# Rework of the QKV phase: smaller key scratch in DRAM, weight staging in spare activation slots, different DMA queues, and a new order of normalisation, modulation and projection tiles

A Trainium2 kernel in Tile, reviewed for correctness before it was run.

## The reference

~~~python
import math
import jax, jax.numpy as jnp
from jax import lax
import numpy as np
D_MODEL = 1024
BATCH = 1
SEQ = 2048
DEPTH = 1
N_MIXERS = 2
EPS = 1e-6
ATT_Q_HEADS = 16
ATT_KV_HEADS = 4
ATT_GROUP = ATT_Q_HEADS // ATT_KV_HEADS
ATT_HEAD_DIM = 64
WINDOW = 128
ATT_BLOCK = 128
REL_BUCKETS = 32
REL_MAX_DIST = 128
RET_HEADS = 4
RET_QK_DIM = D_MODEL // RET_HEADS
RET_V_DIM = 2 * RET_QK_DIM
RET_CHUNK = 128
ROPE_BASE = 10000.0
FFN_HIDDEN = -(-8 * D_MODEL // (3 * 256)) * 256
kernel_name = 'hybrid_swa_sink_retention_encoder'
def rmsnorm(x, g):
    xf = x.astype(jnp.float32)
    y = xf * lax.rsqrt(jnp.mean(xf * xf, axis=-1, keepdims=True) + EPS)
    return (y * g.astype(jnp.float32)).astype(x.dtype)
def t5_bucket(rel):
    nb = REL_BUCKETS // 2
    ret = jnp.where(rel > 0, nb, 0)
    n = jnp.abs(rel)
    max_exact = nb // 2
    nf = jnp.maximum(n, 1).astype(jnp.float32)
    large = max_exact + (jnp.log(nf / max_exact) / math.log(REL_MAX_DIST / max_exact)
                         * (nb - max_exact)).astype(jnp.int32)
    large = jnp.minimum(large, nb - 1)
    return ret + jnp.where(n < max_exact, n, large)
def windowed_gqa_sink(h, w_qkv, w_o, sink, rel_bias):
    B, S, _ = h.shape
    L = ATT_BLOCK
    nb = S // L
    dh = ATT_HEAD_DIM
    qkv = h @ w_qkv
    q, k, v = jnp.split(qkv, [ATT_Q_HEADS * dh, (ATT_Q_HEADS + ATT_KV_HEADS) * dh], axis=-1)
    q = q.reshape(B, nb, L, ATT_KV_HEADS, ATT_GROUP, dh)
    pad = ((0, 0), (L, L), (0, 0), (0, 0))
    kp = jnp.pad(k.reshape(B, S, ATT_KV_HEADS, dh), pad).reshape(B, nb + 2, L, ATT_KV_HEADS, dh)
    vp = jnp.pad(v.reshape(B, S, ATT_KV_HEADS, dh), pad).reshape(B, nb + 2, L, ATT_KV_HEADS, dh)
    k_band = jnp.concatenate([kp[:, :-2], kp[:, 1:-1], kp[:, 2:]], axis=2)
    v_band = jnp.concatenate([vp[:, :-2], vp[:, 1:-1], vp[:, 2:]], axis=2)
    scores = jnp.einsum('bnqhgd,bnkhd->bnhgqk', q, k_band).astype(jnp.float32) * (dh ** -0.5)
    t = jnp.arange(L, dtype=jnp.int32)
    j = jnp.arange(3 * L, dtype=jnp.int32)
    rel = j[None, :] - L - t[:, None]
    bias = rel_bias.astype(jnp.float32)[t5_bucket(rel)]
    bias = jnp.transpose(bias, (2, 0, 1)).reshape(ATT_KV_HEADS, ATT_GROUP, L, 3 * L)
    in_win = jnp.abs(rel) <= WINDOW
    k_abs = jnp.arange(nb, dtype=jnp.int32)[:, None] * L - L + j[None, :]
    in_range = (k_abs >= 0) & (k_abs < S)
    mask = in_win[None] & in_range[:, None, :]
    logits = jnp.where(mask[None, :, None, None], scores + bias[None, None], jnp.float32(-1e30))
    sink_l = jnp.broadcast_to(sink.astype(jnp.float32).reshape(1, 1, ATT_KV_HEADS, ATT_GROUP, 1, 1),
                              logits.shape[:-1] + (1,))
    p = jax.nn.softmax(jnp.concatenate([logits, sink_l], axis=-1), axis=-1)[..., :-1]
    out = jnp.einsum('bnhgqk,bnkhd->bnqhgd', p.astype(v_band.dtype), v_band)
    return out.reshape(B, S, ATT_Q_HEADS * dh) @ w_o
def rotary(x):
    S, d = x.shape[1], x.shape[-1]
    inv = ROPE_BASE ** (-jnp.arange(0, d, 2, dtype=jnp.float32) / d)
    ang = jnp.arange(S, dtype=jnp.float32)[:, None] * inv[None]
    cos = jnp.cos(ang)[None, :, None, :]
    sin = jnp.sin(ang)[None, :, None, :]
    xf = x.astype(jnp.float32)
    x1, x2 = xf[..., : d // 2], xf[..., d // 2:]
    return jnp.concatenate([x1 * cos - x2 * sin, x1 * sin + x2 * cos], axis=-1).astype(x.dtype)
def retention_chunkwise(q, k, v, log_gamma, include_diag):
    B, S, H, dk = q.shape
    dv = v.shape[-1]
    L = RET_CHUNK
    C = S // L
    idx = jnp.arange(L, dtype=jnp.float32)
    diff = idx[:, None] - idx[None, :]
    keep = (diff >= 0) if include_diag else (diff > 0)
    decay_intra = jnp.where(keep[None], jnp.exp(log_gamma[:, None, None] * jnp.maximum(diff, 0.0)[None]), 0.0)
    xi = jnp.exp(log_gamma[:, None] * (idx + 1.0)[None])[None, :, :, None]
    zeta = jnp.exp(log_gamma[:, None] * (L - 1.0 - idx)[None])[None, :, :, None]
    chunk_decay = jnp.exp(log_gamma * L)[None, :, None, None]
    def to_chunks(a):
        return a.reshape(B, C, L, H, a.shape[-1]).transpose(1, 0, 3, 2, 4).astype(jnp.float32)
    def step(state, inp):
        qi, ki, vi = inp
        s = jnp.einsum('bhld,bhmd->bhlm', qi, ki) * decay_intra[None]
        inner = jnp.einsum('bhlm,bhme->bhle', s, vi)
        cross = jnp.einsum('bhld,bhde->bhle', qi * xi, state)
        new_state = state * chunk_decay + jnp.einsum('bhmd,bhme->bhde', ki * zeta, vi)
        return new_state, inner + cross
    state0 = jnp.zeros((B, H, dk, dv), jnp.float32)
    _, out = lax.scan(step, state0, (to_chunks(q), to_chunks(k), to_chunks(v)))
    return out.transpose(1, 0, 3, 2, 4).reshape(B, S, H, dv)
def bidir_retention(h, w_in, w_o, decay_logit_fwd, decay_logit_bwd):
    B, S, _ = h.shape
    H, dk, dv = RET_HEADS, RET_QK_DIM, RET_V_DIM
    proj = h @ w_in
    q, k, v, g = jnp.split(proj, [H * dk, 2 * H * dk, 2 * H * dk + H * dv], axis=-1)
    q = rotary(q.reshape(B, S, H, dk))
    k = rotary(k.reshape(B, S, H, dk) * (dk ** -0.5))
    v = v.reshape(B, S, H, dv)
    lg_f = jax.nn.log_sigmoid(decay_logit_fwd.astype(jnp.float32))
    lg_b = jax.nn.log_sigmoid(decay_logit_bwd.astype(jnp.float32))
    y_f = retention_chunkwise(q, k, v, lg_f, True)
    y_b = retention_chunkwise(q[:, ::-1], k[:, ::-1], v[:, ::-1], lg_b, False)[:, ::-1]
    y = y_f + y_b
    y = y * lax.rsqrt(jnp.mean(y * y, axis=-1, keepdims=True) + EPS)
    y = y.reshape(B, S, H * dv).astype(h.dtype)
    return (jax.nn.silu(g) * y) @ w_o
def swiglu(h, w_in, w_out):
    a, b = jnp.split(h @ w_in, 2, axis=-1)
    return (jax.nn.silu(a) * b) @ w_out
def setup_inputs(seed: int = 0) -> dict:
    key = jax.random.key(seed)
    ks = jax.random.split(key, 20)
    D = D_MODEL
    n_att = (DEPTH + N_MIXERS - 1) // N_MIXERS
    n_ret = DEPTH // N_MIXERS
    f32 = jnp.float32
    def w(k, shape, fan_in, scale=1.0):
        return jax.random.normal(k, shape, f32) * (scale * fan_in ** -0.5)
    att_qkv_w = (ATT_Q_HEADS + 2 * ATT_KV_HEADS) * ATT_HEAD_DIM
    ret_in_w = 2 * RET_HEADS * RET_QK_DIM + 2 * RET_HEADS * RET_V_DIM
    gam = 1.0 - np.exp(np.linspace(math.log(1 / 32), math.log(1 / 512), RET_HEADS))
    base_logit = jnp.asarray(np.log(gam / (1.0 - gam)), f32)
    return {
        'x': jax.random.normal(ks[0], (BATCH, SEQ, D), f32),
        'c': jax.random.normal(ks[1], (BATCH, D), f32),
        'rel_bias': jax.random.normal(ks[2], (REL_BUCKETS, ATT_Q_HEADS), f32) * 0.5,
        'att_w_qkv': w(ks[3], (n_att, D, att_qkv_w), D),
        'att_w_o': w(ks[4], (n_att, ATT_Q_HEADS * ATT_HEAD_DIM, D), ATT_Q_HEADS * ATT_HEAD_DIM),
        'att_sink': jax.random.normal(ks[5], (n_att, ATT_Q_HEADS), f32),
        'ret_w_in': w(ks[6], (n_ret, D, ret_in_w), D),
        'ret_w_o': w(ks[7], (n_ret, RET_HEADS * RET_V_DIM, D), RET_HEADS * RET_V_DIM),
        'ret_decay_fwd': base_logit[None] + 0.1 * jax.random.normal(ks[8], (n_ret, RET_HEADS), f32),
        'ret_decay_bwd': base_logit[None] + 0.1 * jax.random.normal(ks[9], (n_ret, RET_HEADS), f32),
        'ada_w': w(ks[10], (DEPTH, D, 6 * D), D, 0.5),
        'ada_b': 0.02 * jax.random.normal(ks[11], (DEPTH, 6 * D), f32),
        'mix_norm_pre': 1.0 + 0.05 * jax.random.normal(ks[12], (DEPTH, D), f32),
        'mix_norm_post': 1.0 + 0.05 * jax.random.normal(ks[13], (DEPTH, D), f32),
        'ffn_norm_pre': 1.0 + 0.05 * jax.random.normal(ks[14], (DEPTH, D), f32),
        'ffn_norm_post': 1.0 + 0.05 * jax.random.normal(ks[15], (DEPTH, D), f32),
        'ffn_w_in': w(ks[16], (DEPTH, D, 2 * FFN_HIDDEN), D),
        'ffn_w_out': w(ks[17], (DEPTH, FFN_HIDDEN, D), FFN_HIDDEN),
    }
def reference(x, c, rel_bias, att_w_qkv, att_w_o, att_sink, ret_w_in, ret_w_o,
              ret_decay_fwd, ret_decay_bwd, ada_w, ada_b, mix_norm_pre, mix_norm_post,
              ffn_norm_pre, ffn_norm_post, ffn_w_in, ffn_w_out):
    c_act = jax.nn.silu(c)
    for i in range(DEPTH):
        mod = (c_act @ ada_w[i] + ada_b[i])[:, None, :]
        sh1, sc1, g1, sh2, sc2, g2 = jnp.split(mod, 6, axis=-1)
        h = rmsnorm(x, mix_norm_pre[i]) * (1.0 + sc1) + sh1
        j = i // N_MIXERS
        if i % N_MIXERS == 0:
            y = windowed_gqa_sink(h, att_w_qkv[j], att_w_o[j], att_sink[j], rel_bias)
        else:
            y = bidir_retention(h, ret_w_in[j], ret_w_o[j], ret_decay_fwd[j], ret_decay_bwd[j])
        x = x + g1 * rmsnorm(y, mix_norm_post[i])
        h = rmsnorm(x, ffn_norm_pre[i]) * (1.0 + sc2) + sh2
        y = swiglu(h, ffn_w_in[i], ffn_w_out[i])
        x = x + g2 * rmsnorm(y, ffn_norm_post[i])
    return x
_drawn_inputs = setup_inputs
def setup_inputs(seed=0):
    import zlib
    import numpy as np
    out = dict(_drawn_inputs(seed))
    spreads = {}
    factors = {'att_sink': 8.0,
     'mix_norm_pre': 4.959,
     'mix_norm_post': 3.444,
     'ffn_norm_pre': 3.089,
     'ffn_norm_post': 4.093}
    for name, (base, spread) in spreads.items():
        noise = np.random.default_rng([zlib.crc32(name.encode()), seed]).standard_normal(out[name].shape)
        drawn = base * np.exp(spread * noise) if base else spread * noise
        out[name] = __import__('jax').numpy.asarray(drawn.astype(out[name].dtype))
    for name, factor in factors.items():
        out[name] = (out[name] * factor).astype(out[name].dtype)
    return out
~~~

## The kernel before

This version passed the check below.

Parts that the change does not touch are left out, as marked.

~~~python
from contextlib import ExitStack
import numpy as np
import concourse.bass as bass
import concourse.tile as tile
from concourse import mybir
from concourse._compat import with_exitstack
from concourse.masks import make_identity
F32 = mybir.dt.float32
F32R = mybir.dt.float32r
AF = mybir.ActivationFunctionType
ALU = mybir.AluOpType
PSUM = bass.MemoryType.PSUM
DRAM = bass.MemoryType.DRAM
P = 128
S = 2048
D = 1024
KT = D // P
CH = 512
NCH = S // CH
NB = S // P
JB = CH // P
HEADS = 16
KVH = 4
GRP = 4
DH = 64
WIN = 128
QKV_N = (HEADS + 2 * KVH) * DH
NQ = QKV_N // P
HID = 2816
HT = HID // P
HALF = 1024
CPH = HALF // CH
EPS = 1e-6
RLEN = 4 * P - 1
NBUCK = 32
QW = P // GRP
KEYS = 2 * WIN + QW
PRW = 3 * P + 1
ROWS = (0, 2, 1, 3)
NORD = [8, 9, 0, 1, 2, 3, 4, 10, 11, 5, 6, 7]
WAVE = 7
C1 = WAVE * P
C2 = QKV_N - C1
FILL = 17.9
LAG = 2
SLACK = 2
HOLD = 1
PARTS = ((2, 3, 3, 3), (3, 3, 3, 2))
LAST = (1, 3)
SPLIT = ((1, 0), (1, 1), (1, 2), (1, 3))
MD = max(max(p) for p in PARTS)
OPERANDS = ("b11", "t2", "b21", "t3", "t1", "t4", "b22")
# ... lines 53 to 55 left out
def encoder_layer(ctx, tc, a):
# ... lines 57 to 59 left out
    def open_pool(stack, name, bufs=1, side="left", space=None):
        kw = {"space": space} if space is not None else {"side": side}
        return stack.enter_context(tc.tile_pool(name=name, bufs=bufs, reuse_waits="tile", **kw) if space is not DRAM
                                   else tc.tile_pool(name=name, bufs=bufs, space=DRAM))
    const = open_pool(ctx, "const")
    dram = open_pool(ctx, "dram", space=DRAM)
    q_d = [[dram.tile([P, JB * GRP, P], F32, name=f"q_d{c}_{g}") for g in range(KVH)] for c in range(NCH)]
    k_d = [[dram.tile([P, 2, CH], F32, name=f"k_d{c}_{g}") for g in range(KVH)] for c in range(NCH)]
    v_d = [[dram.tile([P, JB, P], F32, name=f"v_d{c}_{g}") for g in range(KVH)] for c in range(NCH)]
    o_d = [[dram.tile([P, KT, P], F32, name=f"o_d{c}_{b}") for b in range(JB)] for c in range(NCH)]
    x1_d = [[dram.tile([P, D], F32, name=f"x1_d{c}_{b}") for b in range(JB)] for c in range(NCH)]
    n_d = [dram.tile([JB, P, D], F32, name=f"n_d{c}") for c in range(CPH)]
    part_of = [[(p, k) for p, m in enumerate(PARTS[i]) for k in range(m)] for i in range(S // HALF)]
    g_d = [[{n: dram.tile([P, 2 if (i, part_of[i][j][0]) in SPLIT else 1, CH], F32, name=f"g_d{i}_{j}_{n}") for n in OPERANDS + ("b12",)}
            for j in range(HT // 2)] for i in range(S // HALF)]
    row_d = [dram.tile([KT, P], F32, name=f"row_d{i}") for i in range(3)]
    hd_d = [[{n: dram.tile([P, CH], F32, name=f"hd_d{i}_{j}_{n}") for n in OPERANDS if n[0] == "t"}
             for j in range(KT // 2)] for i in range(S // HALF)]
    h2_d = [dram.tile([P, KT, CH], F32, name=f"h2_d{c}") for c in range(NCH)]
    tab_d = dram.tile([HEADS, RLEN], F32, name="tab_d")
    mod = const.tile([P, 48], F32, name="mod")
    adab = const.tile([P, 48], F32, name="adab")
    gains = const.tile([P, 4, KT], F32, name="gains")
    nsink = const.tile([P, KVH], F32, name="nsink")
    ones = const.tile([P, P], F32R, name="ones")
    ident = const.tile([P, P], F32, name="ident")
    epsc = const.tile([P, 1], F32, name="epsc")
    coef = const.tile([P, 4, KT], F32, name="coef")
# ... lines 88 to 91 left out
    def rstd_of(alloc, psp, ptag, acc, tag, r=None, direct=False):
        sums = acc if isinstance(acc, list) else [acc]
        n = sums[0].shape[1]
        ps = psp.tile([P, CH], F32, tag=ptag, name=f"nst{tag}")[:, :n]
        if direct or len(sums) > 1:
            for i, sq in enumerate(sums):
                newest["sums"] = pe.matmul(ps, f(ones), sq, start=i == 0, stop=i == len(sums) - 1).ins
        else:
            halves = ev.tile([P, 2, CH], F32R, tag="e", name=f"nhl{tag}")
            hi, lo = halves[:, 0], halves[:, 1]
            dve.tensor_copy(hi, acc)
            dve.tensor_tensor(lo, acc, f(hi), ALU.subtract)
            pe.matmul(ps, ones, hi, start=True, stop=False)
            pe.matmul(ps, ones, lo, start=False, stop=True)
# ... lines 106 to 110 left out
        act.activation(t, r, AF.Square)
        dve.scalar_tensor_tensor(t, ps, EPS, t, ALU.add, ALU.mult)
        dve.tensor_scalar(t, t, -0.5, 1.5, ALU.mult, ALU.add)
        newest["norm"] = dve.tensor_tensor(r, r, t, ALU.mult).ins
        return r
    def rot(pl, tag, bufs):
        return lambda name: pl.tile([P, CH], F32, tag=tag, name=name, bufs=bufs)
# ... lines 118 to 121 left out
    def split(hi, lo, src, eng):
        act.copy(hi, src)
        return eng.tensor_tensor(lo, src, f(hi), ALU.subtract).ins
    oend = ExitStack()
    com = ExitStack()
    xs = open_pool(oend, "xs", 8)
    hs = open_pool(oend, "hs", 12)
    op = open_pool(oend, "op", 2)
    ev = open_pool(com, "ev", 2)
    squared = op.tile([P, 4, CH], F32, tag="o", name="squared")
    normed = op.tile([P, 4, CH], F32, tag="o", name="normed")
# ... lines 133 to 136 left out
    class Chunk:
        def __init__(self, c):
            self.c, self.hh = c, [None] * KT
            self.xt = [xs.tile([P, CH], F32, tag="x", name=f"x{c}_{k}") for k in range(KT)]
            for k in range(KT):
                sp.dma_start(self.xt[k], a["xT"][c, :, k, :])
        def squares(self, engs=(pool, dve)):
            c = self.c
            acc = normed[:, 2]
            for k in range(KT):
                if k == 0:
                    act.activation(acc, self.xt[k], AF.Square)
                else:
                    sq = square_at()
                    act.activation(sq, self.xt[k], AF.Square)
                    engs[k % 2].tensor_tensor(acc, acc, sq, ALU.add)
            self.acc = acc
        def squares0(self):
            sq = [ev.tile([P, GRP, CH], F32, tag="eq", name=f"nsq0_{i}", bufs=2) for i in range(2)]
            sq = [sq[k // GRP][:, k % GRP] for k in range(KT)]
            for k in range(KT):
                act.activation(sq[k], self.xt[k], AF.Square)
                if k % 2:
                    dve.tensor_tensor(sq[k - 1], sq[k - 1], sq[k], ALU.add)
            self.acc = sq[::2]
        def norm(self, psp, ptag):
            self.r = rstd_of(lambda name: square_at(), psp, ptag, self.acc, f"a{self.c}", normed[:, 3])
        def h(self, k):
            return self.scale(k), self.halves(k)
# ... lines 166 to 168 left out
        def halves(self, k):
            xt, c = self.xt[k], self.c
            pair = hs.tile([P, 2, CH], F32R, tag="h", name=f"h{c}_{k}")
            hi, lo = pair[:, 0], pair[:, 1]
            self.hh[k] = (hi, lo)
            act.activation(hi, xt, AF.Identity, bias=mod[:, k:k + 1])
            return dve.scalar_tensor_tensor(lo, xt, mod[:, k:k + 1], f(hi), ALU.add, ALU.subtract).ins
    pairs = {}
    def evac(c, n, ps, psp, ptag):
        if n < KT:
            g, e = n // 2, n % 2
            if (c, g) not in pairs:
                pairs[c, g] = ev.tile([P, 2, JB * GRP, 2, QW], F32R, tag="eq", name=f"eq{c}_{g}", bufs=2)
            t = pairs[c, g]
            hi, lo = (t[:, i, :, e, :].rearrange("p (b s) r -> p b s r", b=JB) for i in range(2))
            src = ps.rearrange("p (b t) -> p b t", t=P)[:, :, ::-1].rearrange("p b (s r) -> p b s r", r=QW)
            act.activation(hi, src, AF.Copy, scale=DH ** -0.5)
            newest["evac"] = dve.scalar_tensor_tensor(lo, src, DH ** -0.5, f(hi), ALU.mult, ALU.subtract).ins
            pairs[c, g, e] = True
            if (c, g, 1 - e) in pairs:
                for j in range(2):
                    for i in range(2):
                        (act if c < 2 else sp).dma_start(q_d[c][g][i * DH:(i + 1) * DH, :, 2 * j * QW:2 * (j + 1) * QW],
                                     f(t[j * DH:(j + 1) * DH, i]).rearrange("p b e r -> p b (e r)"))
            return
        t = ev.tile([P, 2, CH], F32R, tag="e", name=f"e{c}_{n}")
        if n < KT + 2:
            split(t[:, 0], t[:, 1], ps, dve)
            for j in range(2):
                for d in range(2):
                    sp.dma_start(k_d[c][2 * (n - KT) + j][d * DH:(d + 1) * DH], f(t[j * DH:(j + 1) * DH]))
        else:
            vt = ev.tile([P, CH], F32, tag="vt", name=f"vt{c}_{n}", bufs=1)
            act.copy(vt, ps)
            pv = psp.tile([P, CH], F32, tag=ptag, name=f"pvt{c}_{n}")
# ... lines 204 to 211 left out
    with ExitStack() as pa:
        w1 = open_pool(pa, "w1", side="right")
        wave = ExitStack()
        raws = open_pool(wave, "raws0", 14, side="right")
        psA = open_pool(pa, "psA", 8, space=PSUM)
        still = ev.tile([P, CH], F32, tag="vt", name="still", bufs=1).bitcast(F32R)
        dve.memset(f(still), 0.0)
        unread = psA.tile([P, CH], F32, tag="mm", name="unread")
# ... lines 220 to 223 left out
        cs = raws.tile([P, D], F32, tag="raw", name="cs")[:KT, :P]
        act.dma_start(cs, a["c"].rearrange("b (k p) -> (b k) p", p=P))
        silu = act.activation(cs, cs, AF.Silu).ins
        with tc.issue_after(silu):
            act.dma_start(row_d[2], cs)
        tc.keep_in_program_order(act.preload_act_table_set("natural_log_exp_and_others"))
        ch0 = Chunk(0)
        for i in range(2):
            pc = psA.tile([P, CH], F32, tag="mm", name=f"pcb{i}")
# ... lines 233 to 238 left out
                act.copy(cb[:, :CH], pc)
        sp.dma_start(adab, a["ada_b"])
        sp.dma_start(gains, a["gains"])
        def ada_load(t, pl):
            w = pl.tile([P, D], F32, tag="raw", name=f"ada{t}")
            sp.dma_start(w, a["ada_w"][t])
            return t, w
        def ada_reduce(t, w):
            dve.tensor_tensor_reduce(w, w, cb, 1.0, adab[:, t:t + 1], ALU.mult, ALU.add, mod[:, t:t + 1])
        wres = {}
        def w_piece(k, i):
            pl, lo_c, n = (w2, C1, C2) if i else (w1, 0, C1)
            w = raws.tile([P, D], F32, tag="raw", name=f"wqkv{k}_{i}")
            sp.dma_start(w[:, :n], a["w_qkv"][k, :, lo_c:lo_c + n])
            t = pl.tile([P, 2, n], F32R, name=f"w{i}_{k}")
            newest["split"] = split(t[:, 0], t[:, 1], w[:, :n], (dve, pool)[i])
            for j in range(n // P):
                wres[k, NORD[lo_c // P + j]] = (t[:, 0, j * P:(j + 1) * P], t[:, 1, j * P:(j + 1) * P])
            if i:
                wres[k, "v"] = (t[:, 0, :2 * P], t[:, 1, :2 * P])
        with tc.issue_after(silu):
            ch0.squares0()
        ch0.norm(psA, "mm")
        with tc.issue_after(newest["sums"]):
            keep_busy(24)
        steps = []
        pss = {n: psA.tile([P, CH], F32, tag="mm", name=f"psq0_{n}") for n in NORD[:WAVE]}
        for k in range(KT):
            with tc.issue_after(steps[max(k - 2, 0)][0]) if k >= 1 else ExitStack():
                ada_reduce(*ada_load(8 + k, raws))
                ada_reduce(*ada_load(k, raws))
                w_piece(k, 0)
            dve.scalar_tensor_tensor(coef[:, 0, k:k + 1], mod[:, 8 + k:9 + k], 1.0, gains[:, 0, k:k + 1],
                                     ALU.add, ALU.mult)
            with tc.issue_after(steps[k - 2][1]) if k >= 2 else ExitStack():
                steps.append(ch0.h(k))
            for n in NORD[:WAVE]:
                three(pss[n], wres[k, n], ch0.hh[k], k == 0, k == KT - 1)
        for n in NORD[:WAVE]:
            evac(0, n, pss[n], psA, "mm")
        wave.close()
        raws = open_pool(pa, "raws", 4, side="right")
        w2 = open_pool(pa, "w2", side="right")
        for k in range(KT):
            w_piece(k, 1)
        ch1 = Chunk(1)
        ch1.squares()
        vt = {}
        def v_tile(ch, i):
            c = ch.c
            ps = psA.tile([P, CH], F32, tag="mm", name=f"psv{c}_{i}")
# ... lines 290 to 294 left out
            if i == 0:
                vt[c] = [ev.tile([P, 2, CH], F32R, tag="e", name=f"e{c}_v{m}").rearrange("p a b -> p (a b)")
# ... lines 297 to 305 left out
        def qkv_tile(ch, n):
            if n >= KT + 2:
                return v_tile(ch, n - KT - 2)
            ps = psA.tile([P, CH], F32, tag="mm", name=f"psq{ch.c}_{n}")
            for k in range(KT):
                three(ps, wres[k, n], ch.hh[k], k == 0, k == KT - 1)
            evac(ch.c, n, ps, psA, "mm")
        waiting, left = [], list(range(2 * KT, 5 * KT))
        def late_ada(n, keep):
            with tc.issue_after(newest["norm"]):
                while len(waiting) > keep:
                    ada_reduce(*waiting.pop(0))
            for _ in range(min(n, len(left))):
                waiting.append(ada_load(left.pop(0), raws))
        for i, n in enumerate(NORD[WAVE:]):
            qkv_tile(ch0, n)
            if i == 1:
                ch1.norm(psA, "mm")
            if i >= 1:
                ch1.h(2 * i - 2)
                ch1.h(2 * i - 1)
            if i >= 2:
                late_ada(min(i - 1, 2), 2)
        for i, n in enumerate(NORD[WAVE:] + NORD[:WAVE]):
            qkv_tile(ch1, n)
            late_ada(2, 2 if left else 0)
            if i == 0:
                ch2 = Chunk(2)
                ch2.squares()
            if i == 5:
                ch2.norm(psA, "mm")
            if 7 <= i < 11:
                ch2.h(2 * i - 14)
                ch2.h(2 * i - 13)
            if i == 0:
                with tc.issue_after(newest["split"]):
                    for r, h in enumerate(ROWS):
                        pool.dma_start(nsink[r * QW:(r + 1) * QW],
                                       bass.AP(tensor=a["sink"].tensor, offset=a["sink"].offset + h, ap=[[0, QW], [GRP, KVH]]))
                pool.tensor_scalar(nsink, nsink, -1.0, 1.0, ALU.mult, ALU.mult)
                rb = ev.tile([NBUCK + 1, HEADS], F32, tag="rb", name="rb", bufs=1)
                oh = ev.tile([P, CH], F32, tag="vt", name="oh", bufs=1)[:NBUCK + 1, :RLEN]
                tb = oh[:HEADS]
                pool.memset(rb, 1.0)
                with tc.issue_after(newest["split"]):
                    pool.dma_start(rb[:NBUCK], a["rel_bias"])
                    pool.dma_start(oh, a["onehot"])
                pst = psA.tile([P, CH], F32, tag="mm", name="pst")
                pe.matmul(pst[:HEADS, :RLEN], rb, oh, start=True, stop=True)
                act.copy(tb, pst[:HEADS, :RLEN])
                sp.dma_start(tab_d, tb)
    att = ExitStack()
    qkv = open_pool(att, "qkv", 2, side="right")
    bp = open_pool(att, "bp", side="right")
    sm = open_pool(att, "sm", 4, side="right")
    pp = open_pool(att, "pp", side="right")
    ptp = open_pool(att, "ptp", 4, side="right")
    ob = open_pool(att, "ob", 2, side="right")
    wsr = open_pool(com, "wsr", 2)
    ws = open_pool(com, "ws", 2)
    ada_late = open_pool(com, "adal", 2)
    psf = ExitStack()
    psF = open_pool(psf, "psF", 2, space=PSUM)
    psS = open_pool(att, "psS", 2, space=PSUM)
# ... lines 370 to 372 left out
    def load_bias(g):
        bt = bp.tile([P, KEYS], F32, name=f"bias{g}")
        t0 = tab_d[g * GRP:(g + 1) * GRP]
        for i, h in enumerate(ROWS):
            sp.dma_start(bt[i * QW:(i + 1) * QW], bass.AP(tensor=t0.tensor, offset=t0.offset + h * RLEN + 3 * QW,
                                                          ap=[[1, QW], [1, KEYS]]))
        bias[g] = bt
    probs = [pp.tile([P, GRP, PRW], F32, name=f"pr_{i}") for i in range(LAG + 1)]
# ... lines 381 to 386 left out
    def load_qkv(c, g):
        q = qkv.tile([P, JB * GRP, P], F32R, tag="q", name=f"q{c}_{g}")
        sp.dma_start(f(q), q_d[c][g])
        kk = qkv.tile([P, 2, 6 * P], F32R, tag="k", name=f"k{c}_{g}")
        v = qkv.tile([P, 6, P], F32R, tag="v", name=f"v{c}_{g}")
        if c > 0:
            sp.dma_start(f(kk[:, :, :P]), k_d[c - 1][g][:, :, CH - P:])
            sp.dma_start(f(v[:, 0]), v_d[c - 1][g][:, JB - 1])
        sp.dma_start(f(kk[:, :, P:P + CH]), k_d[c][g])
        sp.dma_start(f(v[:, 1:1 + JB]), v_d[c][g])
        if c < NCH - 1:
            sp.dma_start(f(kk[:, :, P + CH:]), k_d[c + 1][g][:, :, :P])
            sp.dma_start(f(v[:, 1 + JB]), v_d[c + 1][g][:, 0])
        loaded[c, g] = (q, kk, v)
    class Unit:
        def __init__(self, c, g, jb):
# ... lines 403 to 408 left out
        def scores(self):
            g, jb, u, j0, j1 = self.g, self.jb, self.u, self.j0, self.j1
            q, kk, _ = loaded[self.c, g]
            pr = probs[(KVH * JB * self.c + JB * g + jb) % len(probs)]
            nm = sm.tile([P, GRP], F32, tag="nm", name=f"nm{u}")
            rs = sm.tile([P, GRP], F32, tag="rs", name=f"rs{u}")
            starts = [P - QW * (i + 1) for i in range(GRP)]
            spans = [(max(s, j0 * P), min(s + KEYS, j1 * P)) for s in starts]
            sinks = ends_of(pr, spans[0][1], PRW + spans[1][1] - spans[0][1], GRP)
            pool.tensor_scalar(sinks, nsink[:, g:g + 1].to_broadcast([P, GRP]), 1.0, 1.0, ALU.mult, ALU.mult)
            for i, (lo, hi) in enumerate(spans):
                n = hi - lo
                ps = psS.tile([P, CH], F32, tag="s", name=f"s{u}_{i}")
                qs = q[:, jb * GRP + i, :]
                for e in range(2):
                    m = pe.matmul(ps[:, :n], qs, kk[:, e, jb * P + lo:jb * P + hi], start=e == 0, stop=e == 1)
                    if i == e == 0:
                        self.first = m.ins
                dve.tensor_tensor_reduce(pr[:, i, lo:hi], ps[:, :n], bias[g][:, lo - starts[i]:hi - starts[i]], -1.0,
                                         nsink[:, g:g + 1], ALU.add, ALU.min, nm[:, i:i + 1])
                act.activation(pr[:, i, lo:hi + 1], pr[:, i, lo:hi + 1], AF.Exp, bias=nm[:, i:i + 1], scale=-1.0,
                               accum_out=rs[:, i:i + 1])
            dve.reciprocal(rs, rs)
            for i, (lo, hi) in enumerate(spans):
                pool.tensor_scalar(pr[:, i, lo:hi], pr[:, i, lo:hi], rs[:, i:i + 1], 1.0, ALU.mult, ALU.mult)
            if j1 == 3:
                pool.memset(ends_of(pr, PRW + spans[1][1], PRW - QW, GRP - 1), 0.0)
            self.pr = pr
        def values(self):
            c, g, jb, u, j0, j1, pr = self.c, self.g, self.jb, self.u, self.j0, self.j1, self.pr
            v = loaded[c, g][2]
            po = psV.tile([P, CH], F32, tag="o", name=f"o{u}")
            for jj in range(j0, j1):
                pt = psT.tile([P, CH], F32, tag="t", name=f"t{u}_{jj}")
                for i in range(GRP):
                    pe.transpose(pt[:, i * P:(i + 1) * P], pr[:, i, jj * P:(jj + 1) * P], ident)
                phi = ptp.tile([P, CH], F32R, tag="phi", name=f"phi{u}_{jj}")
                plo = ptp.tile([P, CH], F32R, tag="plo", name=f"plo{u}_{jj}")
# ... lines 447 to 450 left out
            low = ob.tile([DH, CH], F32, tag="low", name=f"low{u}")
            of = ob.tile([DH, GRP, P], F32, tag="of", name=f"of{u}")
            act.copy(low, po[DH:, :])
            dve.tensor_tensor(of[:, :, ::-1].rearrange("p h (i r) -> p h i r", r=QW),
                              po[:DH, :].rearrange("p (i h r) -> p h i r", h=GRP, r=QW),
                              low.rearrange("p (i h r) -> p h i r", h=GRP, r=QW), ALU.add)
            sp.dma_start(o_d[c][jb][:, 2 * g:2 * g + 2].rearrange("(e d) i t -> d e (i t)", e=2),
                         of.rearrange("d (e i) t -> d e (i t)", e=2))
    def fill_qkv(ch, nxt):
        for i, n in enumerate([8, 9, 10, 11] + list(range(8))):
            ni = NORD.index(n)
            raw = wsr.tile([P, KT, P], F32, tag="raw", name=f"wsr{ch.c}_{n}")
            newest["wsr"] = sp.dma_start(raw, a["w_qkv"][:, :, ni * P:(ni + 1) * P].rearrange("k p c -> p k c")).ins
            w = ws.tile([P, 2, KT, P], F32R, tag="w", name=f"ws{ch.c}_{n}", bufs=2)
            split(w[:, 0], w[:, 1], raw, pool)
            ps = psF.tile([P, CH], F32, tag="mm", name=f"psq{ch.c}_{n}")
            for k in range(KT):
# ... lines 468 to 472 left out
            if nxt is not None:
                if i == 0:
                    with tc.issue_after(newest["wsr"]):
                        nxt = nxt()
                elif i == 1:
                    nxt.squares()
                elif i == 3:
                    nxt.norm(psF, "mm")
                elif i >= 4:
                    with tc.issue_after(newest["evac"]):
                        nxt.scale(i - 4)
                        if i >= 8:
# ... lines 485 to 494 left out
    def rstd_col(pl, ss, tag):
        v, r, t = (pl.tile([P, 1], F32, tag=n, name=f"{n}{tag}", bufs=3) for n in ("v", "r", "t"))
        if len(ss) == 2:
            dve.scalar_tensor_tensor(v, ss[0], EPS, ss[1], ALU.add, ALU.add)
        else:
            dve.tensor_scalar(v, ss[0], EPS, None, ALU.add)
        act.activation(r, v, AF.Ln)
        act.activation(r, r, AF.Exp, scale=-0.5)
        dve.scalar_tensor_tensor(t, r, v, r, ALU.mult, ALU.mult)
        dve.tensor_scalar(t, t, -0.5, 1.5, ALU.mult, ALU.add)
        dve.tensor_tensor(r, r, t, ALU.mult)
        return r
    class TokenBlock:
        def __init__(self, c, b, apart=False, lo=pool, late=False):
            self.late = late
            self.c, self.b, self.u = c, b, f"{c}_{b}"
            if apart:
                t = [nq.tile([P, D], F32, tag="n", name=f"ol{self.u}_{i}", bufs=5).bitcast(F32R) for i in range(2)]
            else:
                t = op.tile([P, 2, D], F32R, tag="o", name=f"ol{self.u}")
# ... lines 515 to 518 left out
        def begin(self):
            self.x = (xq if self.late else yq).tile([P, D], F32, tag="x", name=f"xr{self.u}", bufs=2)
            sp.dma_start(self.x, a["x"][self.c, self.b])
            self.z = yq.tile([P, D], F32, tag="z", name=f"z{self.u}", bufs=3)
            self.ss = yq.tile([P, 3], F32, tag="ss", name=f"so{self.u}", bufs=3)
# ... lines 524 to 529 left out
        def evac(self, ps, i):
            if i == 0:
                self.begin()
            sq = yq.tile([P, CH], F32, tag="sq", name=f"ysq{self.u}_{i}", bufs=1)
            act.activation(sq, ps, AF.Square, scale=D ** -0.5, accum_out=self.ss[:, i:i + 1])
            dve.tensor_tensor(self.z[:, i * CH:(i + 1) * CH], ps, g1row[:, i * CH:(i + 1) * CH], ALU.mult)
        def ends(self):
            c, b, z, ss = self.c, self.b, self.z, self.ss
            r = rstd_col(yq, (ss[:, :1], ss[:, 1:2]), f"o{self.u}")
            dve.scalar_tensor_tensor(z, z, r, self.x, ALU.mult, ALU.add)
            act.activation(self.x, z, AF.Square, scale=D ** -0.5, accum_out=ss[:, 2:])
            act.dma_start(x1_d[c][b], z)
            r = rstd_col(yq, (ss[:, 2:],), f"x{self.u}")
            if c < CPH:
                self.n = nq.tile([P, D], F32, tag="n", name=f"n{self.u}", bufs=5)
# ... lines 545 to 548 left out
        def fill(self, hold=None, between=None):
            for i in range(2):
                ps = psF.tile([P, CH], F32, tag="mm", name=f"py{self.u}_{i}")
                for k in range(KT):
                    while hold is not None and hold() is None:
                        yield None
                    with tc.issue_after(hold()) if hold is not None and i == k == 0 else ExitStack():
                        self.product(ps, i, k)
                    yield 3
# ... lines 558 to 561 left out
    def turned(src, c, k, alloc):
        ps = psF.tile([P, CH], F32, tag="mm", name=f"ph{c}_{k}")
# ... lines 564 to 569 left out
    def fillers_qkv():
        box = {}
        def third():
            box[3] = Chunk(3)
            return box[3]
        yield from fill_qkv(ch2, third)
        yield from fill_qkv(box[3], None)
    def differences(b11, b12, b21, b22, give, engs=(pool, dve)):
# ... lines 578 to 594 left out
    def turns(c, blocks):
        for k0 in range(0, KT, 2):
            hs_ = [turned(lambda b: blocks[b].n[:, k * P:(k + 1) * P], c, k,
                          lambda name: nq.tile([P, CH], F32, tag="h", name=name, bufs=4)) for k in (k0, k0 + 1)]
            if c % CPH:
                pair_steps(c, k0, hs_, lambda name: nq.tile([P, CH], F32, tag="f", name=name, bufs=2), (pool, pool))
            yield 4
    def fillers_o():
        before = None
        for c in range(NCH - 1):
            while done < (c + 1) * KVH * JB:
                yield None
            blocks = []
            for b in range(JB):
                blocks.append(TokenBlock(c, b))
                yield from blocks[b].fill((lambda: units[-1].first) if c == NCH - 2 and b >= JB - HOLD else None, before)
            before = turns(c, blocks) if c < CPH else None
        for x in final:
            yield from x.fill()
    def proj_raw(i, m):
        raw = ada_late.tile([P, D], F32, tag="raw", name=f"wor{i}_{m}").rearrange("p (e c) -> p e c", e=2)
        sp.dma_start(raw, a["w_o"][2 * m:2 * m + 2, :, i * CH:(i + 1) * CH].rearrange("e p c -> p e c"))
        return i, m, raw
    def proj_split(i, m, raw):
        for e in range(2):
            if i == 0 and m < 2:
                w = [xs.tile([P, CH], F32, tag="x", name=f"wo{i}_{m}_{e}_{j}").bitcast(F32R) for j in range(2)]
            else:
                w = hs.tile([P, 2, CH], F32R, tag="h", name=f"wo{i}_{m}_{e}")
                w = [w[:, 0], w[:, 1]]
            split(*w, raw[:, e], (dve, pool)[e])
            wo_s[i, 2 * m + e] = w
    def output_weights():
        raws_ = [proj_raw(0, 0), proj_raw(0, 1)]
        yield
        for i in range(4):
            proj_split(*raws_.pop(0))
            if i < 2:
                raws_.append(proj_raw(0, 2 + i))
            yield
    class Budget:
        def __init__(self, gen):
            self.gen, self.due = gen, 0.0
        def pull(self, t, behind=None):
            self.due += t
            with tc.issue_after(behind) if behind is not None else ExitStack():
                self.run()
        def run(self):
            while self.gen is not None and self.due > 0:
                try:
                    t = next(self.gen)
# ... lines 646 to 651 left out
        def drain(self):
            self.pull(1e9)
    units = [Unit(c, g, jb) for c in range(NCH) for g in range(KVH) for jb in range(JB)]
    half, done = len(units) // 2, 0
    load_qkv(0, 0)
    load_bias(0)
    attn = ExitStack()
    wo_s, final = {}, []
    def filling():
        nonlocal yq, nq, g1row
        yield from fillers_qkv()
        dve.tensor_tensor(coef[:, 1, :], mod[:, 16:24], gains[:, 1, :], ALU.mult)
        dve.scalar_tensor_tensor(coef[:, 2, :], mod[:, 32:40], 1.0, gains[:, 2, :], ALU.add, ALU.mult)
        raws_ = [proj_raw(1, m) for m in range(2)]
        for m in range(2, 4):
            proj_split(*raws_.pop(0))
            raws_.append(proj_raw(1, m))
        for x in raws_:
            proj_split(*x)
# ... lines 671 to 673 left out
        g1row = yq.tile([P, D], F32, name="g1row")
        make_row(coef[:, 1, :], g1row, yq.tile([P, CH], F32, tag="sq", name="growt0", bufs=1), 0,
                 psF.tile([P, CH], F32, tag="mm", name="pgrow0"))
# ... lines 677 to 679 left out
    weights = output_weights()
    for i, un in enumerate(units):
        un.scores()
        if i < KVH - 1:
            load_bias(i + 1)
        if un.jb == 0 and i + JB < len(units):
            nx = units[i + JB]
            load_qkv(nx.c, nx.g)
        if 22 <= i < half:
            next(weights, None)
        if i >= LAG:
            units[i - LAG].values()
            done = i - LAG + 1
        if i >= len(units) - LAG:
            final.append(TokenBlock(NCH - 1, len(final), True))
        fill.pull(FILL, units[max(i - SLACK, 0)].first)
    for un in units[-LAG:]:
# ... lines 697 to 699 left out
    attn.close()
    ffn = ExitStack()
    st0 = ExitStack()
    wi = [open_pool(ffn, "wi0", side="right"), None]
    ww = [open_pool(ffn, "ww0", side="right"), None]
    hA = open_pool(ffn, "hA", KT // 2, side="right")
    b21p = open_pool(ffn, "b21", KT // 2, side="right")
    xq = open_pool(st0, "xq", side="right")
    wbufs = (7, 7)
    psc = ExitStack()
    psC = open_pool(psc, "psC", 6, space=PSUM)
    K2 = KT // 2
    def temp(name, tag="t", bufs=None):
        return tmp.tile([P, CH], F32, tag=tag, name=name, bufs=bufs)
    def last_blocks(bs):
        blocks = [TokenBlock(NCH - 1, b, late=True) for b in bs]
        for x in blocks:
            for i in range(2):
                ps = psC.tile([P, CH], F32, tag="p", name=f"py{x.u}_{i}")
# ... lines 719 to 722 left out
    class Operands:
# ... lines 724 to 726 left out
        def slot(self, n, k):
            pl = hA if n in ("b11", "t2") else b21p if n == "b21" else t3p if n in ("t3", "t1") else hB
            t = pl.tile([P, 2, CH], F32R, tag=n, name=f"h{n}{self.u}_{k}")
            self.ops[n][k] = (t[:, 0], t[:, 1])
# ... lines 731 to 739 left out
    class Block:
        STEPS = tuple(zip(("a11", "s2", "a12", "s3", "s1", "a22", "s4"), OPERANDS))
        def __init__(self, ops, i, u, wa, wb):
            self.ops, self.u, m = ops, u, ops.m
            pl = wi[(i + 1) % 2 if i or ops.u != "0" else 0]
            raw = pl.tile([P, 2, 2 * m, P], F32, tag="raw", name=f"wir{u}")
# ... lines 746 to 748 left out
            sm_ = {n: pl.tile([P, m, P], F32, tag=n, name=f"{n}_{u}", bufs=1) for n in ("s1", "s2", "s4")}
# ... lines 750 to 756 left out
            for e, (n, _) in enumerate(self.STEPS):
                side = int(e >= 3 and ww[1] is not None)
                w = ww[side].tile([P, 2, m, P], F32R, tag="w", bufs=wbufs[side], name=f"w{n}_{u}")
                split(w[:, 0], w[:, 1], src[n], dve)
                self.w[n] = w
        def step(self, i):
            an, bn = self.STEPS[i]
            w, h, m = self.w[an], self.ops.ops[bn], self.ops.m
            ps = psC.tile([P, CH], F32, tag="p", name=f"pc{i}_{self.u}")
# ... lines 766 to 846 left out
    def first_weights():
        raws, m = [], PARTS[0][0]
        for k in range(m):
            raws.append([hA.tile([P, 2, CH], F32R, tag="b11", name=f"wr0_{k}_{e}") for e in range(2)])
# ... lines 851 to 853 left out
        for k in range(m):
            a11, a12, a21, a22 = [f(raws[k][e])[:, i] for i in range(2) for e in range(2)]
            s1 = f(hA.tile([P, 2, CH], F32R, tag="t2", name=f"ws0_{k}"))[:, 0]
# ... lines 857 to 860 left out
        for i in range(2):
            for k in range(m):
                t = b21p.tile([P, 2, CH], F32R, tag="b21", name=f"g0_{i}_{k}")
# ... lines 864 to 867 left out
        for i, n in enumerate(("a12", "s1", "a11")):
            for k, src in enumerate(first_src):
                t = t3p.tile([P, 2, CH], F32R, tag="t3" if i < 2 else "t1", name=f"wo0_{n}_{k}")
# ... lines 871 to 878 left out
    def late_h():
        todo = [(c, k) for c in range(CPH, NCH) for k in range(KT)]
        got = {}
        def fetch():
            if todo:
                c, k = todo.pop(0)
                n = got[c, k] = cbp.tile([P, CH], F32, tag="cb", name=f"ln{c}_{k}", bufs=2)
# ... lines 886 to 924 left out
    def gate():
        for i in range(2):
            cb = cbp.tile([P, CH], F32, tag="cb", name=f"cb{i}", bufs=2)
# ... lines 928 to 951 left out
    PRODUCTS = (("a12", "b21", "a", (0, 0)), ("s1", "t1", "b", (1, 1)), ("a11", "b11", "a", (0, 0)), ("s2", "t2", "a", (0, 1)),
                ("s3", "t3", "a", (1, 1)), ("a22", "t4", "a", (1, 0)), ("s4", "b22", "b", (0, 1)))
    FRESH = 3
    PLAIN = (("a11", "b11"), ("a12", "b21"), ("a21", "b12"), ("a22", "b22"))
    WB, GB = 11, 12
# ... lines 957 to 968 left out
    class Weights:
        def __init__(self):
            self.at, self.n, self.src, self.w = 3, len(first_w), first_src, first_w
        def load(self, hf, p):
            self.src = []
            for k in range(PARTS[hf][p]):
                u = f"{hf}_{p}_{k}"
                j = sum(PARTS[hf][:p]) + k
                raw = rp.tile([P, 2, 2, CH], F32, tag=f"raw{k}", name=f"wr{u}")
# ... lines 978 to 982 left out
                s1 = rp.tile([P, CH], F32, tag=f"s{k}", name=f"ws{u}")
# ... lines 984 to 986 left out
        def put(self, n=1):
            for _ in range(n):
# ... lines 989 to 995 left out
                for k, src in enumerate(self.src):
                    t = wo.tile([P, 2, CH], F32R, tag=f"w{self.n % WB}", name=f"wo{hf}_{p}_{name}_{k}")
# ... lines 998 to 1004 left out
    class Grams:
        def __init__(self):
            self.at, self.n, self.g = 2, len(first_g), first_g
        def load(self, n=1):
            for _ in range(n):
# ... lines 1010 to 1013 left out
                for k in range(PARTS[hf][p]):
                    d = g_d[hf][sum(PARTS[hf][:p]) + k][names((hf, p), i)[1]]
                    t = gp.tile([P, 2, CH], F32R, tag=f"g{self.n % GB}", name=f"g{hf}_{p}_{i}_{k}")
# ... lines 1017 to 1025 left out
    def product(hf, p, i, b):
        m = PARTS[hf][p]
        _, _, tag, at = PRODUCTS[i]
        if i < FRESH:
            bank[tag, b] = psO.tile([P, CH], F32, tag=tag, name=f"po{hf}_{p}_{i}_{b}")
# ... lines 1031 to 1040 left out
        else:
            pl = (zC if at[0] else zB) if hf else zA
            y = z[hf, b, at] = pl.tile([P, CH], F32, tag=f"z{at[0]}{at[1]}", name=f"z{hf}_{b}_{at[0]}{at[1]}", bufs=JB)
            act.copy(y, ps)
    grow = zB.tile([P, D], F32, name="grow")
    def plain(j, b):
        hf, p = LAST
        for i in range(2):
            ps = psO.tile([P, CH], F32, tag="ab"[i], name=f"pl{j}_{b}_{i}")
# ... lines 1050 to 1059 left out
    def finish(hf, j, b):
        c = hf * CPH + j
        x1 = yp.tile([P, D], F32, tag="x1", name=f"x1_{c}_{b}", bufs=4)
# ... lines 1063 to 1065 left out
        ss = yp.tile([P, 2], F32, tag="ss", name=f"ss{c}_{b}", bufs=3)
        ys = [z[hf, b, (i, j)] for i in range(2)]
        for i in range(2):
            sq = yp.tile([P, CH], F32, tag="sq", name=f"sq{c}_{b}_{i}", bufs=2)
# ... lines 1070 to 1093 left out
    for hf, p in parts[:-1]:
# ... lines 1095 to 1104 left out
        if (hf, p) == (0, 0):
            with tc.issue_after(latest[0]):
                make_row(coef[:, 3, :], grow, yp.tile([P, CH], F32, tag="sq", name="growt1", bufs=2), 1,
                         psO.tile([P, CH], F32, tag="a", name="pgrow1"))
# ... lines 1109 to 1131 left out
def kernel(x, c, rel_bias, att_w_qkv, att_w_o, att_sink, ret_w_in, ret_w_o, ret_decay_fwd, ret_decay_bwd,
# ... lines 1133 to 1157 left out
    aps = {k: nc.dram_tensor(k, v.shape, F32, kind="ExternalInput").ap() for k, v in arrays.items()}
    aps["out"] = nc.dram_tensor("out", (NCH, JB, P, D), F32, kind="ExternalOutput").ap()
# ... lines 1160 to 1165 left out
~~~

## The change

The change shortens the first phase of the encoder layer. Keys are stored once in DRAM and duplicated across the two partition halves on load. Half of the second weight piece is prefetched into idle `hs` slots, and the late `ada_w` loads move to the GpSimd queue. The statistics of chunk 1 start one tile earlier, chunk 0's squares are summed further before the ones-matmul, and chunk 1 walks its tiles in plain `NORD` order.

~~~diff
--- before.py
+++ after.py
@@ -63,9 +63,9 @@
                                    else tc.tile_pool(name=name, bufs=bufs, space=DRAM))
     const = open_pool(ctx, "const")
     dram = open_pool(ctx, "dram", space=DRAM)
     q_d = [[dram.tile([P, JB * GRP, P], F32, name=f"q_d{c}_{g}") for g in range(KVH)] for c in range(NCH)]
-    k_d = [[dram.tile([P, 2, CH], F32, name=f"k_d{c}_{g}") for g in range(KVH)] for c in range(NCH)]
+    k_d = [[dram.tile([DH, 2, CH], F32, name=f"k_d{c}_{g}") for g in range(KVH)] for c in range(NCH)]
     v_d = [[dram.tile([P, JB, P], F32, name=f"v_d{c}_{g}") for g in range(KVH)] for c in range(NCH)]
     o_d = [[dram.tile([P, KT, P], F32, name=f"o_d{c}_{b}") for b in range(JB)] for c in range(NCH)]
     x1_d = [[dram.tile([P, D], F32, name=f"x1_d{c}_{b}") for b in range(JB)] for c in range(NCH)]
     n_d = [dram.tile([JB, P, D], F32, name=f"n_d{c}") for c in range(CPH)]
@@ -157,9 +157,11 @@
             for k in range(KT):
                 act.activation(sq[k], self.xt[k], AF.Square)
                 if k % 2:
                     dve.tensor_tensor(sq[k - 1], sq[k - 1], sq[k], ALU.add)
-            self.acc = sq[::2]
+                if k % 4 == 3:
+                    dve.tensor_tensor(sq[k - 3], sq[k - 3], sq[k - 1], ALU.add)
+            self.acc = sq[::4]
         def norm(self, psp, ptag):
             self.r = rstd_of(lambda name: square_at(), psp, ptag, self.acc, f"a{self.c}", normed[:, 3])
         def h(self, k):
             return self.scale(k), self.halves(k)
@@ -187,17 +189,16 @@
             pairs[c, g, e] = True
             if (c, g, 1 - e) in pairs:
                 for j in range(2):
                     for i in range(2):
-                        (act if c < 2 else sp).dma_start(q_d[c][g][i * DH:(i + 1) * DH, :, 2 * j * QW:2 * (j + 1) * QW],
+                        sp.dma_start(q_d[c][g][i * DH:(i + 1) * DH, :, 2 * j * QW:2 * (j + 1) * QW],
                                      f(t[j * DH:(j + 1) * DH, i]).rearrange("p b e r -> p b (e r)"))
             return
         t = ev.tile([P, 2, CH], F32R, tag="e", name=f"e{c}_{n}")
         if n < KT + 2:
             split(t[:, 0], t[:, 1], ps, dve)
             for j in range(2):
-                for d in range(2):
-                    sp.dma_start(k_d[c][2 * (n - KT) + j][d * DH:(d + 1) * DH], f(t[j * DH:(j + 1) * DH]))
+                sp.dma_start(k_d[c][2 * (n - KT) + j], f(t[j * DH:(j + 1) * DH]))
         else:
             vt = ev.tile([P, CH], F32, tag="vt", name=f"vt{c}_{n}", bufs=1)
             act.copy(vt, ps)
             pv = psp.tile([P, CH], F32, tag=ptag, name=f"pvt{c}_{n}")
@@ -238,18 +239,22 @@
             else:
                 act.copy(cb[:, :CH], pc)
         sp.dma_start(adab, a["ada_b"])
         sp.dma_start(gains, a["gains"])
-        def ada_load(t, pl):
+        def ada_load(t, pl, q=sp):
             w = pl.tile([P, D], F32, tag="raw", name=f"ada{t}")
-            sp.dma_start(w, a["ada_w"][t])
+            q.dma_start(w, a["ada_w"][t])
             return t, w
         def ada_reduce(t, w):
             dve.tensor_tensor_reduce(w, w, cb, 1.0, adab[:, t:t + 1], ALU.mult, ALU.add, mod[:, t:t + 1])
         wres = {}
+        early = [f(hs.tile([P, 2, CH], F32R, tag="h", name=f"wqkv{k}_1")).rearrange("p a b -> p (a b)") for k in range(KT // 2)]
         def w_piece(k, i):
             pl, lo_c, n = (w2, C1, C2) if i else (w1, 0, C1)
-            w = raws.tile([P, D], F32, tag="raw", name=f"wqkv{k}_{i}")
+            if i and k < len(early):
+                w = early[k]
+            else:
+                w = raws.tile([P, D], F32, tag="raw", name=f"wqkv{k}_{i}")
             sp.dma_start(w[:, :n], a["w_qkv"][k, :, lo_c:lo_c + n])
             t = pl.tile([P, 2, n], F32R, name=f"w{i}_{k}")
             newest["split"] = split(t[:, 0], t[:, 1], w[:, :n], (dve, pool)[i])
             for j in range(n // P):
@@ -265,10 +270,12 @@
         pss = {n: psA.tile([P, CH], F32, tag="mm", name=f"psq0_{n}") for n in NORD[:WAVE]}
         for k in range(KT):
             with tc.issue_after(steps[max(k - 2, 0)][0]) if k >= 1 else ExitStack():
                 ada_reduce(*ada_load(8 + k, raws))
-                ada_reduce(*ada_load(k, raws))
+                shift = ada_load(k, raws)
                 w_piece(k, 0)
+            with tc.issue_after(steps[k - 1][1]) if k >= 1 else ExitStack():
+                ada_reduce(*shift)
             dve.scalar_tensor_tensor(coef[:, 0, k:k + 1], mod[:, 8 + k:9 + k], 1.0, gains[:, 0, k:k + 1],
                                      ALU.add, ALU.mult)
             with tc.issue_after(steps[k - 2][1]) if k >= 2 else ExitStack():
                 steps.append(ch0.h(k))
@@ -276,10 +283,10 @@
                 three(pss[n], wres[k, n], ch0.hh[k], k == 0, k == KT - 1)
         for n in NORD[:WAVE]:
             evac(0, n, pss[n], psA, "mm")
         wave.close()
+        w2 = open_pool(pa, "w2", side="right")
         raws = open_pool(pa, "raws", 4, side="right")
-        w2 = open_pool(pa, "w2", side="right")
         for k in range(KT):
             w_piece(k, 1)
         ch1 = Chunk(1)
         ch1.squares()
@@ -315,24 +322,24 @@
             with tc.issue_after(newest["norm"]):
                 while len(waiting) > keep:
                     ada_reduce(*waiting.pop(0))
             for _ in range(min(n, len(left))):
-                waiting.append(ada_load(left.pop(0), raws))
+                waiting.append(ada_load(left.pop(0), raws, pool))
         for i, n in enumerate(NORD[WAVE:]):
             qkv_tile(ch0, n)
-            if i == 1:
+            if i == 0:
                 ch1.norm(psA, "mm")
             if i >= 1:
                 ch1.h(2 * i - 2)
                 ch1.h(2 * i - 1)
             if i >= 2:
-                late_ada(min(i - 1, 2), 2)
-        for i, n in enumerate(NORD[WAVE:] + NORD[:WAVE]):
+                late_ada(2 + (i == 4), 2)
+        for i, n in enumerate(NORD):
             qkv_tile(ch1, n)
-            late_ada(2, 2 if left else 0)
+            late_ada(3, 2 if left else 0)
             if i == 0:
                 ch2 = Chunk(2)
-                ch2.squares()
+                ch2.squares((dve, dve))
             if i == 5:
                 ch2.norm(psA, "mm")
             if 7 <= i < 11:
                 ch2.h(2 * i - 14)
@@ -389,14 +396,17 @@
         sp.dma_start(f(q), q_d[c][g])
         kk = qkv.tile([P, 2, 6 * P], F32R, tag="k", name=f"k{c}_{g}")
         v = qkv.tile([P, 6, P], F32R, tag="v", name=f"v{c}_{g}")
         if c > 0:
-            sp.dma_start(f(kk[:, :, :P]), k_d[c - 1][g][:, :, CH - P:])
+            for d in range(2):
+                sp.dma_start(f(kk[d * DH:(d + 1) * DH, :, :P]), k_d[c - 1][g][:, :, CH - P:])
             sp.dma_start(f(v[:, 0]), v_d[c - 1][g][:, JB - 1])
-        sp.dma_start(f(kk[:, :, P:P + CH]), k_d[c][g])
+        for d in range(2):
+            sp.dma_start(f(kk[d * DH:(d + 1) * DH, :, P:P + CH]), k_d[c][g])
         sp.dma_start(f(v[:, 1:1 + JB]), v_d[c][g])
         if c < NCH - 1:
-            sp.dma_start(f(kk[:, :, P + CH:]), k_d[c + 1][g][:, :, :P])
+            for d in range(2):
+                sp.dma_start(f(kk[d * DH:(d + 1) * DH, :, P + CH:]), k_d[c + 1][g][:, :, :P])
             sp.dma_start(f(v[:, 1 + JB]), v_d[c + 1][g][:, 0])
         loaded[c, g] = (q, kk, v)
     class Unit:
         def __init__(self, c, g, jb):
~~~

## The check

The check is the build for the chip, then a run in the instruction-level simulator with its race detector on. The run must end, and the outputs must be finite and agree with the reference within bounds. The ways it can end:

A. it passes
B. a data race: two accesses to the same memory (SBUF, PSUM or DRAM) that nothing orders, a PSUM bank conflict among them
C. a semaphore race: a wait that different increments can meet, or an increment or clear that is not ordered with a wait and can change what the wait sees
D. deadlock or hang: instructions wait on each other for ever, whether the build finds the cycle, the simulator stops, or the run times out
E. NaN or inf turns up in an output or on the way
F. wrong values: finite, but they differ from the reference by more than the check allows
G. a read of memory that was never written or still holds another tile's data, or an access out of bounds
H. the build refuses the kernel: no space, an operand or instruction that the hardware rules do not allow, or a check of the builder such as low-precision accumulation
I. the chip stops the program with an error

## The review, before the run

**Least trusted place: `if i == 0: ch1.norm(psA, "mm")` in the chunk-0 loop.** `NORD[WAVE:]` is `[10, 11, 5, 6, 7]`, so i=0 is `v_tile(ch0, 0)` and i=1 is `v_tile(ch0, 1)`. The norm used to follow both. It now sits between them.

- Slots of tag `e`: `ev` has 2. `v_tile` allocates `vt[c] = [ev.tile([P, 2, CH], F32R, tag="e", name=f"e{c}_v{m}")...` only `if i == 0` and keeps the list in a dict for the second call. Two 512-column PSUM tiles fill these 1024-column tiles. The omitted lines most plausibly write part of both in the first call and the rest in the second. If so, both `e` slots stay taken until `v_tile(ch0, 1)` has been evacuated and stored.
- What the norm needs: `ch1.squares()` leaves `acc` as one view, so `rstd_of` takes the `else` branch. That branch asks for `halves = ev.tile([P, 2, CH], F32R, tag="e", ...)`, a third `e` tile. It cannot be written before `vt[0]` is released.
- PSUM tag `mm`: the code first writes `psv0_0`, then `nst` (the norm), then `psv0_1`. First writes within a tag keep code order, so `psv0_1` cannot start before the first matmul into `nst`. That matmul reads `hi` from `halves`.
- The resulting cycle: `nst` waits for `halves`. `halves` waits for the release of an `e` slot. The release waits for the evacuation of `psv0_1`. `psv0_1` waits behind `nst`. Free banks do not help, because the block is order and not count. The scheduler should find this when the kernel is built.
- In the old order `nst` came after `psv0_1`, so `halves` only waited for a store.

**Other places checked**
- Chunk 1 in `NORD` order: the v tiles fall at i=7 and 8, and `ch2.norm` is at i=5. No `e` tile comes between them, so the pattern does not recur.
- `early`: 8 chunk-0 `h` tiles plus 4 staging tiles make exactly 12 `hs` slots. First writes follow code order (`ch0.h` first), although `tile()` is called earlier. `ch1.h(0..3)` then takes the staging slots after the splits. Only columns `:n` = 640 of 1024 are written and read.
- `late_ada(3, 2)` can leave 5 loads waiting on 4 `raws` slots. The fifth waits for a reduce that comes later in the code but depends only on its own load and an earlier norm, so there is no cycle. 7 loads in the chunk-0 loop plus 17 in chunk 1 make 24, and `keep` of 0 drains them at i=6.
- Pools: `w2` is 8 × 5 KB and `raws` is 4 × 4 KB, 56 KB in total, equal to `raws0`. Swapping their order costs no space, and `w2` is bound before `w_piece(k, 1)` uses it.
- `k_d` is now `[DH, 2, CH]`. One write of `[64, 2, 512]` per head and two loads per region cover all 128 partitions of `kk`, with the same halo columns as before.
- `squares0`: after k=3, `sq[0]` holds squares 0 to 3; after k=7, `sq[4]` holds 4 to 7. `sq[::4]` therefore gives two operands and still takes the full fp32 list branch.
- `shift`: `steps[k - 1]` exists for k≥1. The reduce precedes `ch0.h(k)`, which reads `mod[:, k]`, and its edge points backwards to the previous `halves`.
- Queue moves (q stores to `sp`, late `ada_w` to `pool`): plain same-dtype copies, ordered by Tile's tracked dependencies.

The remaining doubt is the omitted body of `v_tile`: a layout that first writes the second `vt` tile only in the second call would leave a slot for `halves`.

Chances: A 22%, B 2%, C 1%, D 68%, E 1%, F 2%, G 1%, H 2%, I 1%.

Forecast: D.

## The result

The version deadlocked.

~~~text
DeadlockException: Deadlock detected!
Tile x2_0_1217 (needed by I-1225, InstDMACopy from kernel.py::142) is waiting for a slot of tag 'x' of pool 'xs' (bufs=8); all of that tag's slots are held by x1_0_877, x1_1_878, x1_2_879, x1_3_880, x1_4_881, x1_5_882, x1_6_883, x1_7_884.
Tile ada20_1172 (needed by I-1173, InstDMACopy from kernel.py::245) is waiting for a slot of tag 'raw' of pool 'raws' (bufs=4); all of that tag's slots are held by ada16_1087, ada17_1089, ada18_1127, ada19_1129.
Tile nhla1_968 (needed by I-969, InstTensorCopy from kernel.py::102) is waiting for a slot of tag 'e' of pool 'ev' (bufs=2); all of that tag's slots are held by e0_v0_957, e0_v1_958.
If the tiles on a line above must be live at the same time, raise bufs= for their tag or give some of them another tag.
  line 1170, in kernel: with tile.TileContext(nc, schedule_with_timeline_sim=True) as tc:
~~~

## The repair

A later version passed the same check. Against the failing version:

~~~diff
--- before.py
+++ after.py
@@ -155,20 +155,20 @@
             sq = [ev.tile([P, GRP, CH], F32, tag="eq", name=f"nsq0_{i}", bufs=2) for i in range(2)]
             sq = [sq[k // GRP][:, k % GRP] for k in range(KT)]
             for k in range(KT):
                 act.activation(sq[k], self.xt[k], AF.Square)
                 if k % 2:
                     dve.tensor_tensor(sq[k - 1], sq[k - 1], sq[k], ALU.add)
                 if k % 4 == 3:
                     dve.tensor_tensor(sq[k - 3], sq[k - 3], sq[k - 1], ALU.add)
             self.acc = sq[::4]
-        def norm(self, psp, ptag):
-            self.r = rstd_of(lambda name: square_at(), psp, ptag, self.acc, f"a{self.c}", normed[:, 3])
+        def norm(self, psp, ptag, direct=False):
+            self.r = rstd_of(lambda name: square_at(), psp, ptag, self.acc, f"a{self.c}", normed[:, 3], direct)
         def h(self, k):
             return self.scale(k), self.halves(k)
         def scale(self, k):
             xt = self.xt[k]
             return dve.scalar_tensor_tensor(xt, xt, coef[:, 0, k:k + 1], self.r, ALU.mult, ALU.mult).ins
         def halves(self, k):
             xt, c = self.xt[k], self.c
             pair = hs.tile([P, 2, CH], F32R, tag="h", name=f"h{c}_{k}")
             hi, lo = pair[:, 0], pair[:, 1]
@@ -321,19 +321,19 @@
         def late_ada(n, keep):
             with tc.issue_after(newest["norm"]):
                 while len(waiting) > keep:
                     ada_reduce(*waiting.pop(0))
             for _ in range(min(n, len(left))):
                 waiting.append(ada_load(left.pop(0), raws, pool))
         for i, n in enumerate(NORD[WAVE:]):
             qkv_tile(ch0, n)
             if i == 0:
-                ch1.norm(psA, "mm")
+                ch1.norm(psA, "mm", True)
             if i >= 1:
                 ch1.h(2 * i - 2)
                 ch1.h(2 * i - 1)
             if i >= 2:
                 late_ada(2 + (i == 4), 2)
         for i, n in enumerate(NORD):
             qkv_tile(ch1, n)
             late_ada(3, 2 if left else 0)
             if i == 0:
~~~

## Which parts matter

Each of these was run through the same check:

- only the part of the repair at lines 164 to 165 (from `def norm(self, psp, ptag):`) of the failing version: deadlocked, as before

## Why

**The fault.** The edit `if i == 1:` → `if i == 0:` before `ch1.norm(psA, "mm")` put a third tile of tag `e` inside the live range of two others. Pool `ev` has 2 slots for that tag.

**Code order.** `NORD[WAVE:]` is `[10, 11, 5, 6, 7]`, and `qkv_tile` sends every `n >= KT + 2` (10 and up) to `v_tile(ch, n - KT - 2)`.

1. At i=0, `qkv_tile(ch0, 10)` is `v_tile(ch0, 0)`. Under `if i == 0:` it creates the list `vt[c]`, which holds `e0_v0` and `e0_v1`. These are the holders.
2. Still at i=0, `ch1.norm` calls `rstd_of`. `ch1.squares()` leaves one view in `acc`, so `len(sums)` is 1 and the `else` branch runs `halves = ev.tile([P, 2, CH], F32R, tag="e", ...)`. This is `nhla1`, the waiter. The tool's numbers agree with this order: 957 and 958, then 968.
3. At i=1, `qkv_tile(ch0, 11)` is `v_tile(ch0, 1)`, which makes no list of its own and so works on the same two tiles.

**Who waits for whom.** `nhla1` needs a slot of `e0_v0` or `e0_v1`, and their release needs work that stands after `nhla1` in the code. The message shows both slots held. A tile gets its slot only at its first write, so both holders had been written to by then.

That later work cannot overtake the norm. The norm's PSUM tile `nst` and `psv0_1` share tag `mm`, and first writes within a tag keep code order. The first write of `nst` is the matmul on `hi`, which lies in `halves`. So `psv0_1` stands behind `nst`, `nst` behind `nhla1`, and `nhla1` behind the evacuation of `psv0_1`.

**The other two lines of the message are consequences.**

- The `x1_*` tiles stay held because `ch1.h` needs the result of the norm.
- `late_ada` loads 16 and 17 at i=2, then 18 and 19 at i=3, which fills all four `raws` slots. The load of `ada20` at i=4 needs the reduce of 16 or 17, which is issued after `newest["norm"]`.

**The repair.** `norm` gains a `direct` parameter and passes it to `rstd_of`, and the call becomes `ch1.norm(psA, "mm", True)`. `rstd_of` then takes the branch `if direct or len(sums) > 1`. There the matmul reads `acc` (`normed[:, 2]`) against `f(ones)`, and no `e` tile is created.

`nst` still stands between the two v tiles, but it no longer depends on an `e` slot. This removes the demand that closed the cycle, so it is a cure and not a silenced check.

Both parts are needed. The signature change alone deadlocked as before, since `direct=False` leaves the path as it was. The call alone was not run; as written it would pass an argument the old `norm` does not accept.

All other edits stay in the version that passed, so none of them is a cause by itself. These include `k_d`, `early`, the queue moves, the larger `late_ada` counts, the pool order and `NORD` for chunk 1.

Moving the norm back to `i == 1` would also be expected to break the cycle. This is not run.

**Not settled.** The body of `v_tile` is left out, so which part of each tile each call fills is not shown. The tool names no wait of `psv0_1`. The `mm` order is the link the shown code supports, but some other in-order constraint could hold the second v tile back as well.

## On a chip

This program never reaches a chip, because the build stops with `DeadlockException` while it assigns slots. If the same circular order were issued as semaphore waits, it would hang: the Trainium skill, "Debugging Trainium Hangs", lists an unsatisfiable set of dependencies or waits as a cause of kernel hangs. No run on a chip is shown.

## The review in hindsight

The review was right in letter and, as far as the message and the repair show, in mechanism. The deciding step was to resolve `NORD[WAVE:]` into tile kinds, which showed that i=0 and i=1 are the two calls of `v_tile`. It then asked which branch of `rstd_of` the norm takes and counted three `e` tiles against two slots. It also gave the link that makes this a cycle and not a delay: `nst` stands before `psv0_1` in tag `mm`.

It left one doubt open, whether both `e` tiles are already written after the first call. The lines that decide this are left out. The tool's list of holders, `e0_v0_957, e0_v1_958`, answers it.

Its clearance of the five waiting `ada` loads on four `raws` slots also held. The `raws` line of the message is downstream of the norm, and the repaired version keeps those counts and passes.

## What to carry to other kernels

When a call is moved between two trips of a loop, list the tiles that stay live across that point, and count the call's own tiles of the same tags against `bufs`. Include tiles made inside helpers, and check which branch of the helper runs. A full tag becomes a deadlock when every holder's release comes later in code order and must follow the waiter, for example through a PSUM tag shared by both. When a deadlock message has several lines, look for one whose holders do not themselves wait on another line; there may be none if the cycle runs through several lines.
